# A change to a kernel

A Trainium2 kernel in Tile. Each change is traced through the code before it is run; then its result is given, and at the end why.

## The inputs

From the reference program:

~~~python
D_MODEL = 1024
BATCH = 1
SEQ = 2048
DEPTH = 1
GRID_W = 64
ATTN_HEADS = 8
HEAD_DIM = 64
ATTN_WIDTH = ATTN_HEADS * HEAD_DIM
WIN_ROWS = 8
WIN_COLS = 16
Q_COLS = 16
BAND_COLS = 2 * WIN_COLS
CONV_WIDTH = D_MODEL - ATTN_WIDTH
CONV_K = 31
IN_WIDTH = 3 * ATTN_WIDTH + 2 * CONV_WIDTH
N_EXPERTS = 16
EC_CAPACITY_FACTOR = 2
EXPERT_FF = 2048
NORM_EPS = 1e-6
kernel_name = "hybrid_natten_conformer_ec_moe_encoder"
_drawn_inputs = setup_inputs
def setup_inputs(seed: int = 0) -> dict:
    key = jax.random.key(seed)
    ks = jax.random.split(key, 20)
    f32 = jnp.float32
    nrm = lambda k, shape, scale: jax.random.normal(k, shape, f32) * scale
    gain = lambda k, shape: 1.0 + 0.02 * jax.random.normal(k, shape, f32)
    return {
        "x": jax.random.normal(ks[0], (BATCH, SEQ, D_MODEL), f32),
        "norm1_g": gain(ks[1], (DEPTH, D_MODEL)),
        "w_in": nrm(ks[2], (DEPTH, D_MODEL, IN_WIDTH), D_MODEL ** -0.5),
        "rpb": nrm(ks[3], (DEPTH, ATTN_HEADS, 2 * WIN_ROWS - 1, 2 * WIN_COLS - 1), 0.02),
        "conv_w": nrm(ks[4], (DEPTH, CONV_K, CONV_WIDTH), CONV_K ** -0.5),
        "conv_b": nrm(ks[5], (DEPTH, CONV_WIDTH), 0.02),
        "conv_ln_g": gain(ks[6], (DEPTH, CONV_WIDTH)),
        "conv_ln_b": nrm(ks[7], (DEPTH, CONV_WIDTH), 0.02),
        "attn_out_g": gain(ks[8], (DEPTH, ATTN_WIDTH)),
        "conv_out_g": gain(ks[9], (DEPTH, CONV_WIDTH)),
        "w_out": nrm(ks[10], (DEPTH, D_MODEL, D_MODEL), (2 * DEPTH * D_MODEL) ** -0.5),
        "norm2_g": gain(ks[11], (DEPTH, D_MODEL)),
        "w_router": nrm(ks[12], (DEPTH, D_MODEL, N_EXPERTS), D_MODEL ** -0.5),
        "w_gate": nrm(ks[13], (DEPTH, N_EXPERTS, D_MODEL, EXPERT_FF), D_MODEL ** -0.5),
        "w_up": nrm(ks[14], (DEPTH, N_EXPERTS, D_MODEL, EXPERT_FF), D_MODEL ** -0.5),
        "w_down": nrm(ks[15], (DEPTH, N_EXPERTS, EXPERT_FF, D_MODEL), (2 * DEPTH * EXPERT_FF) ** -0.5),
        "final_g": gain(ks[16], (D_MODEL,)),
    }
def setup_inputs(seed=0):
    import zlib
    import numpy as np
    out = dict(_drawn_inputs(seed))
    spreads = {}
    factors = {'norm1_g': 2.822,
     'rpb': 5.79,
     'conv_b': 3.305,
     'conv_ln_g': 4.918,
     'conv_ln_b': 5.644,
     'attn_out_g': 5.829,
     'conv_out_g': 5.747,
     'norm2_g': 5.831,
     'final_g': 2.859}
    for name, (base, spread) in spreads.items():
        noise = np.random.default_rng([zlib.crc32(name.encode()), seed]).standard_normal(out[name].shape)
        drawn = base * np.exp(spread * noise) if base else spread * noise
        out[name] = __import__('jax').numpy.asarray(drawn.astype(out[name].dtype))
    for name, factor in factors.items():
        out[name] = (out[name] * factor).astype(out[name].dtype)
    return out
~~~

## The kernel

This version passes the check below.

~~~python
from contextlib import ExitStack
import concourse.bass as bass
import concourse.tile as tile
from concourse import mybir
from concourse.masks import make_identity
from concourse._compat import with_exitstack
F32 = mybir.dt.float32
F32R = mybir.dt.float32r
BF16 = mybir.dt.bfloat16
I32 = mybir.dt.int32
AF = mybir.ActivationFunctionType
ALU = mybir.AluOpType
AX = mybir.AxisListType
P = 128
T = 2048
D = 1024
H = 8
E = 16
FF = 2048
CAP = 256
EPS = 1e-6
NEG = -1.0e30
BIG = 1024.0
EULER = 2.718281828459045
N_SLOTS = 22
NORM_POOL = 2
POOL_LO = 1
LAG = 9
RG = [(0, 0, 12), (1, 4, 16), (1, 12, 16), (2, 20, 12)]
RV_ROWS = [12, 16, 12]
CB = [(0, 0, 24), (1, 8, 32), (1, 24, 32), (2, 40, 24)]
CV_COLS = [24, 32, 24]
CBO = [0, 3, 1, 2]
TB_OFF = [0, 1920, 960]
TB_W = 3200
PV_G1, PV_CW, PV_CB, PV_OG = 0, 8, 132, 136
PV_N = 144
C_ONES, C_TRI, C_IOTA, C_BASE, C_AUX = 0, 128, 256, 512, 528
C_N = 528 + 32
@with_exitstack
def kernel_body(
    ctx: ExitStack,
    tc: tile.TileContext,
    x: bass.AP,
    xT: bass.AP,
    w_in: bass.AP,
    tb: bass.AP,
    pv: bass.AP,
    rows: bass.AP,
    w_router: bass.AP,
    w_out: bass.AP,
    w_gate: bass.AP,
    w_up: bass.AP,
    w_down: bass.AP,
    cst: bass.AP,
    out: bass.AP,
):
    nc = tc.nc
    ctx.enter_context(tc.manual_schedule())
    const = ctx.enter_context(tc.tile_pool(name="const", bufs=1))
    dram = ctx.enter_context(tc.tile_pool(name="dram", bufs=1, space=bass.MemoryType.DRAM))
    psum = ctx.enter_context(tc.tile_pool(name="psum", bufs=8, space=bass.MemoryType.PSUM))
    tiny = ctx.enter_context(tc.tile_pool(name="tiny", bufs=4))
    sm = ctx.enter_context(tc.tile_pool(name="sm", bufs=8))
    big = ctx.enter_context(tc.tile_pool(name="big", bufs=N_SLOTS))
    counter = [0]
    def uid(s):
        counter[0] += 1
        return f"{s}{counter[0]}"
    def slot(shape, dt=F32):
        return big.tile(shape, dt, tag="s", name=uid("s"))
    def e2(shape, dt=F32):
        return sm.tile(shape, dt, tag="e2", name=uid("e"))
    def col(n=1, dt=F32, tag="c"):
        return tiny.tile([P, n], dt, tag=f"{tag}{n}", name=uid("c"))
    def bank(shape, dt=F32):
        return psum.tile(shape, dt, tag="b", name=uid("b"))
    pe = [None]
    def mm(o, l, r, start, stop):
        pe[0] = nc.tensor.matmul(o, l, r, start=start, stop=stop)
    def tr(o, i, idt):
        pe[0] = nc.tensor.transpose(o, i, idt)
    def load(dst, src):
        i = nc.sync.dma_start(dst, src)
        tc.add_manual_dep(
            i.ins, pe[0].ins.name, mybir.DependencyInfo(mybir.DependencyClass.Sync, mybir.DependencyReason.DATA),
            reason="load order",
        )
    def mm3(o, lh, ll, rh, rl, start, stop):
        mm(o, lh, rh, start, False)
        mm(o, lh, rl, False, False)
        mm(o, ll, rh, False, stop)
    def split(hi, lo, src):
        nc.scalar.activation(hi, src, AF.Copy)
        nc.vector.tensor_tensor(lo, src, hi.bitcast(F32), op=ALU.subtract)
    ident = const.tile([P, P], F32, name="ident")
    make_identity(nc, ident)
    pv_sb = const.tile([P, PV_N], F32, tag="pv", name="pv_sb")
    nc.sync.dma_start(pv_sb, pv)
    nhalf = const.tile([P, 8], F32, name="nhalf")
    nc.gpsimd.memset(nhalf, -0.5)
    one = const.tile([P, 1], F32, name="one")
    nc.gpsimd.memset(one, 1.0)
    euler = const.tile([P, E], F32, name="euler")
    nc.gpsimd.memset(euler, EULER)
    def rsqrt_mean(ss, n, k=1, r=None):
        a = col(k)
        nc.vector.tensor_scalar(a, ss, 1.0 / n, EPS, op0=ALU.mult, op1=ALU.add)
        if r is None:
            r = col(k)
        nc.gpsimd.tensor_tensor(out=r, in0=a, in1=nhalf[:, :k], op=ALU.pow)
        return r
    qh_scr = dram.tile([H * 64, T], F32R, name="qh_scr")
    ql_scr = dram.tile([H * 64, T], F32R, name="ql_scr")
    kh_scr = dram.tile([H * 64, T], F32R, name="kh_scr")
    kl_scr = dram.tile([H * 64, T], F32R, name="kl_scr")
    v_scr = dram.tile([H, 4, 64, 8, P], F32R, name="v_scr")
    dw_scr = dram.tile([4, P, 4, 512], F32, name="dw_scr")
    y_scr = dram.tile([4, P, 4, 512], F32, name="y_scr")
    acc = dram.tile([T, D], F32, name="acc")
    h2_scr = dram.tile([T, D], F32, name="h2_scr")
    hT = []
    def load_xT(c):
        ts_ = []
        for dh in range(2):
            t = slot([P, 4, 512])
            nc.sync.dma_start(
                t, xT[dh * 512 : (dh + 1) * 512, c * 512 : (c + 1) * 512].rearrange("(a p) t -> p a t", p=P)
            )
            ts_.append(t)
        return ts_
    def load_x(c):
        ts_ = []
        for hf in range(2):
            t = slot([P, 2, D])
            r0 = c * 512 + hf * 256
            nc.sync.dma_start(t, x[r0 : r0 + 256, :].rearrange("(a p) d -> p a d", p=P))
            ts_.append(t)
        return ts_
    def norm_scale(xs):
        ms = col(4, tag="ms")
        for j in range(4):
            t = xs[j // 2][:, j % 2, :]
            nc.scalar.activation(t, t, AF.Square, accum_out=ms[:, j : j + 1])
        return rsqrt_mean(ms, D, 4)
    def spread(r):
        rb = bank([P, 512])
        for j in range(4):
            tr(rb[:, j * P : (j + 1) * P], r[:, j : j + 1].to_broadcast([P, P]), ident)
        return rb
    def norm_apply(c, xt, rb):
        parts = [(slot([P, 4, 512], F32R), slot([P, 4, 512], F32R)) for _ in xt]
        def rest(k):
            dh, bs = k // 2, slice(2 * (k % 2), 2 * (k % 2) + 2)
            hi, lo = parts[dh]
            eng = nc.gpsimd if k == POOL_LO and c else nc.vector
            eng.tensor_tensor(out=lo[:, bs], in0=xt[dh][:, bs], in1=hi[:, bs].bitcast(F32), op=ALU.subtract)
        for k in range(4):
            dh, b = divmod(k, 2)
            v = xt[dh]
            for a in range(2 * b, 2 * b + 2):
                g = pv_sb[:, PV_G1 + dh * 4 + a : PV_G1 + dh * 4 + a + 1]
                nc.vector.scalar_tensor_tensor(v[:, a, :], v[:, a, :], g, rb, op0=ALU.mult, op1=ALU.mult)
            bs = slice(2 * b, 2 * b + 2)
            nc.scalar.activation(parts[dh][0][:, bs], v[:, bs], AF.Copy)
            if k:
                rest(k - 1)
        rest(3)
        hT.append(parts)
    def load_w(*cols):
        raw = const.tile([P, 8, 256], F32, tag="ab", name=uid("raw"))
        n = 256 // len(cols)
        for s, f0 in enumerate(cols):
            nc.sync.dma_start(
                raw[:, :, s * n : (s + 1) * n], w_in[:, f0 : f0 + n].rearrange("(d p) f -> p d f", p=P)
            )
        return raw
    def split_w(raw, s, eng=None):
        w = slot([P, 2, 8, P], F32R)
        v = raw[:, :, s * P : (s + 1) * P]
        nc.scalar.activation(w[:, 0], v, AF.Copy)
        (eng or nc.gpsimd).tensor_tensor(out=w[:, 1], in0=v, in1=w[:, 0].bitcast(F32), op=ALU.subtract)
        return w
    def proj(ps, w, c, permute=False):
        for d in range(8):
            rh, rl = hT[c][d // 4][0][:, d % 4, :], hT[c][d // 4][1][:, d % 4, :]
            if permute:
                rh = rh.rearrange("p (r b c) -> p b r c", r=8, b=4)
                rl = rl.rearrange("p (r b c) -> p b r c", r=8, b=4)
            mm3(ps, w[:, 0, d, :], w[:, 1, d, :], rh, rl, d == 0, d == 7)
    fill, later = [], []
    now, credit = [0], [0.0]
    def pump(t):
        now[0] += t
        credit[0] += t
        while fill and credit[0] >= fill[0][0]:
            cost, f = fill.pop(0)
            credit[0] -= cost
            f()
        if not fill:
            credit[0] = 0.0
        while later and later[0][0] <= now[0]:
            later.pop(0)[1]()
    def conv_block(i, u):
        a = slot([P, T])
        tap_w = lambda k: pv_sb[:, PV_CW + i * 31 + k : PV_CW + i * 31 + k + 1]
        def first():
            nc.vector.tensor_scalar(
                a, u, tap_w(15), pv_sb[:, PV_CB + i : PV_CB + i + 1], op0=ALU.mult, op1=ALU.add
            )
        def tap(k):
            sh = k - 15
            s, e = max(0, -sh), T - max(0, sh)
            nc.vector.scalar_tensor_tensor(
                a[:, s:e], u[:, s + sh : e + sh], tap_w(k), a[:, s:e], op0=ALU.mult, op1=ALU.add
            )
        def to_tokens(b):
            ps = bank([P, 4, P])
            for j in range(4):
                tr(ps[:, j, :], a[:, (b * 4 + j) * P : (b * 4 + j + 1) * P], ident)
            st = e2([P, 4, P])
            nc.scalar.activation(st, ps, AF.Copy)
            nc.scalar.dma_start(dw_scr[b, :, :, i * P : (i + 1) * P], st)
        def finish():
            for b in range(4):
                later.append((now[0] + LAG + 4 * b, lambda b=b: to_tokens(b)))
        return [(1.3, first)] + [(2.3, lambda k=k: tap(k)) for k in range(31) if k != 15] + [(0, finish)]
    def a_or_g(w, c):
        ps = bank([P, 512])
        proj(ps, w, c)
        return ps
    def gate_a(i, u, wa, wg, c, between=None):
        pg = a_or_g(wg, c)
        sg = e2([P, 512])
        nc.scalar.activation(sg, pg, AF.Sigmoid)
        if between:
            between()
        pa = a_or_g(wa, c)
        nc.vector.tensor_tensor(u[:, c * 512 : (c + 1) * 512], pa, sg, op=ALU.mult)
    def q_part(b, w, c):
        ps = bank([P, 512])
        proj(ps, w, c, permute=True)
        hi, lo = e2([P, 512], F32R), e2([P, 512], F32R)
        nc.scalar.activation(hi, ps, AF.Copy, scale=0.125)
        nc.vector.scalar_tensor_tensor(lo, ps, 0.125, hi.bitcast(F32), op0=ALU.mult, op1=ALU.subtract)
        cs = slice(c * 512, (c + 1) * 512)
        nc.sync.dma_start(qh_scr[b * P : (b + 1) * P, cs].bitcast(F32), hi.bitcast(F32))
        nc.sync.dma_start(ql_scr[b * P : (b + 1) * P, cs].bitcast(F32), lo.bitcast(F32))
    def k_part(b, w, c):
        ps = bank([P, 512])
        proj(ps, w, c)
        hi, lo = e2([P, 512], F32R), e2([P, 512], F32R)
        split(hi, lo, ps)
        cs = slice(c * 512, (c + 1) * 512)
        nc.sync.dma_start(kh_scr[b * P : (b + 1) * P, cs].bitcast(F32), hi.bitcast(F32))
        nc.sync.dma_start(kl_scr[b * P : (b + 1) * P, cs].bitcast(F32), lo.bitcast(F32))
    def v_part(hh, wh, wl, t):
        c, j = divmod(t, 4)
        ps = bank([P, 256])
        for d in range(8):
            lh = hT[c][d // 4][0][:, d % 4, j * P : (j + 1) * P]
            ll = hT[c][d // 4][1][:, d % 4, j * P : (j + 1) * P]
            mm3(ps, lh, ll, wh[:, d, :], wl[:, d, :], d == 0, d == 7)
        st = e2([P, 4, P], F32R)
        parts = st.rearrange("p (a b) (k d) -> p a (b k) d", b=2, k=2)
        split(parts[:, :, 0::3], parts[:, :, 1:3], ps.rearrange("p (a b d) -> p a b d", a=2, b=2))
        r0 = 2 * (t % 2)
        nc.scalar.dma_start(
            v_scr[hh * 4 : (hh + 1) * 4, r0 : r0 + 2, :, t // 2, :].rearrange("h r c d -> (r c) h d").bitcast(F32),
            st.bitcast(F32),
        )
    heads = {}
    tbs, vts = {}, {}
    def load_qk(h):
        qt = slot([P, T], F32R)
        hs = slice(h * 64, (h + 1) * 64)
        for scr, o in ((qh_scr, (h % 2) * 64), (ql_scr, (1 - h % 2) * 64)):
            load(qt[o : o + 64].bitcast(F32), scr[hs].bitcast(F32))
        kh = slot([P, T], F32R)
        load(kh.bitcast(F32), kh_scr[hs].bitcast(F32).unsqueeze(0).to_broadcast([2, 64, T]))
        heads[h] = [qt, kh, None]
    def load_kl(h):
        if h % 2 == 0:
            kl = slot([P, T], F32R)
            load(kl.bitcast(F32), kl_scr[h * 64 : (h + 2) * 64, :].bitcast(F32))
        else:
            kl = heads[h - 1][2]
        heads[h][2] = kl
    def load_v(h, k):
        vt = slot([P, 2, 8, P], F32R)
        for j, cb in enumerate(CBO[2 * k : 2 * k + 2]):
            _, c0, ncol = CB[cb]
            load(vt[: 4 * ncol, j].bitcast(F32), v_scr[h, :, c0 : c0 + ncol].bitcast(F32))
            vts[h, cb] = vt[:, j]
    def load_tb(h, k):
        o, w = ((0, TB_OFF[1]), (TB_OFF[1], TB_W - TB_OFF[1]))[k]
        t = slot([P, w])
        load(t, tb[h, :, o : o + w])
        tbs[h, k] = t
    jobs = [("q", 1), ("a", 1), ("q", 2), ("q", 3), ("a", 2), ("k", 0), ("k", 1), ("a", 3), ("k", 2), ("k", 3), ("v", 0), ("v", 1)]
    ws, raws = {}, {}
    def fetch(n):
        kind, i = jobs[n]
        if kind == "a":
            raws[n] = load_w(2048 + i * P, 1536 + i * P)
        elif kind == "v":
            raws[n] = load_w(1024 + i * 256)
        elif i % 2 == 0:
            raws[n] = raws[n + 1] = load_w(512 * (kind == "k") + i * P)
    def prepare(n):
        kind, i = jobs[n]
        raw = raws.pop(n)
        if kind == "v":
            wh, wl = slot([P, 8, 256], F32R), slot([P, 8, 256], F32R)
            nc.scalar.activation(wh, raw, AF.Copy)
            nc.gpsimd.tensor_tensor(out=wl, in0=raw, in1=wh.bitcast(F32), op=ALU.subtract)
            ws[n] = (wh, wl)
        elif kind == "a":
            ws[n] = [split_w(raw, 0), split_w(raw, 1)]
        else:
            ws[n] = [split_w(raw, i % 2)]
    xs, xts = {}, {}
    xs[0] = load_x(0)
    raw = load_w(2048, 1536)
    xts[0] = load_xT(0)
    r = norm_scale(xs[0])
    rb = spread(r)
    wg, wa = split_w(raw, 0, nc.vector), split_w(raw, 1, nc.vector)
    raw = load_w(0)
    xs[1], xts[1] = load_x(1), load_xT(1)
    norm_apply(0, xts[0], rb)
    xs[2], xts[2] = load_x(2), load_xT(2)
    wq, raws[0] = split_w(raw, 0), raw
    u = slot([P, T])
    for c in range(4):
        if c < 3:
            r = norm_scale(xs[c + 1])
        gate_a(0, u, wa, wg, c)
        if c < 3:
            rb = spread(r)
            norm_apply(c + 1, xts[c + 1], rb)
            if c == 0:
                xs[3], xts[3] = load_x(3), load_xT(3)
        if c == 3:
            prepare(0)
        q_part(0, wq, c)
    fill += conv_block(0, u)
    for n, (kind, i) in enumerate(jobs):
        if n + 1 < len(jobs):
            fetch(n + 1)
        w = ws.pop(n)
        if kind == "a":
            u = slot([P, T])
        for c in range(4):
            if c == 2 and n + 1 < len(jobs):
                prepare(n + 1)
            if kind == "a":
                gate_a(i, u, w[1], w[0], c)
                pump(9.4)
            elif kind == "v":
                if i == 1 and c == 3:
                    break
                for t in range(4):
                    v_part(i, *w, c * 4 + t)
                    pump(2.5)
                if i == 1:
                    if c == 0:
                        load_qk(0)
                        load_kl(0)
                    elif c == 1:
                        load_tb(0, 0)
                        load_tb(0, 1)
                        load_v(0, 0)
            else:
                (q_part if kind == "q" else k_part)(i, w[0], c)
                pump(4.4)
        if kind == "a":
            fill += conv_block(i, u)
    attn = [slot([P, T]) for _ in range(4)]
    ys, ymv, wo = {}, {}, {}
    def conv_load(c):
        ys[c] = slot([P, 4, 512])
        ymv[c] = col(8, tag="mv")
        load(ys[c], dw_scr[c])
    def conv_stats(c, t):
        bst = col(6, tag="bs")
        nc.vector.bn_stats(bst, ys[c][:, t])
        nc.vector.bn_aggr(ymv[c][:, 2 * t : 2 * t + 2], bst)
    def conv_rstd(c):
        ymv[c, "r"] = rsqrt_mean(ymv[c].rearrange("p (r k) -> p r k", k=2)[:, :, 1], 1.0, 4)
    def conv_norm(c, t):
        y = ys[c][:, t]
        nc.vector.tensor_scalar(
            y, y, ymv[c][:, 2 * t : 2 * t + 1], ymv[c, "r"][:, t : t + 1], op0=ALU.subtract, op1=ALU.mult
        )
        nc.gpsimd.tensor_tensor(out=y, in0=y, in1=ln_gb[:, 0], op=ALU.mult)
        nc.gpsimd.tensor_tensor(out=y, in0=y, in1=ln_gb[:, 1], op=ALU.add)
    def conv_store(c):
        nc.gpsimd.dma_start(y_scr[c], ys[c])
    def wo_load(b):
        raw = slot([P, 2, D])
        load(raw, w_out[b * 256 : (b + 1) * 256, :].rearrange("(e p) f -> p e f", p=P))
        wo[b] = [None, None, raw]
    def wo_lead(b, s, k):
        if wo[b][0] is None:
            wo[b][0:2] = slot([P, 2, D], F32R), slot([P, 2, D], F32R)
        hi, lo, raw = (v[:, s, k * 512 : (k + 1) * 512] for v in wo[b])
        nc.gpsimd.tensor_scalar(hi, raw, pv_sb[:, PV_OG + b * 2 + s : PV_OG + b * 2 + s + 1], None, op0=ALU.mult)
    def wo_rest(b, s, k):
        hi, lo, raw = (v[:, s, k * 512 : (k + 1) * 512] for v in wo[b])
        g = pv_sb[:, PV_OG + b * 2 + s : PV_OG + b * 2 + s + 1]
        nc.vector.scalar_tensor_tensor(lo, raw, g, hi.bitcast(F32), op0=ALU.mult, op1=ALU.subtract)
    tiles = [(h, cb, rg) for h in range(H) for cb in CBO for rg in range(4)]
    st_p, st_ps, pts, sums, outs = {}, {}, {}, {}, {}
    def scores(i):
        h, cb, rg = tiles[i]
        cv, c0, ncol = CB[cb]
        rv, r0, nr = RG[rg]
        if rg == 0:
            sums[h, cb] = (col(4, tag="nm"), col(4, tag="rs"))
        bt = tbs[h, cv % 2]
        boff = TB_OFF[cv] % TB_OFF[1] + sum(RV_ROWS[:rv]) * ncol
        n = nr * ncol
        qt, kh, kl = heads[h]
        off = (h % 2) * 64
        qs = slice((rg * 4 + cb) * P, (rg * 4 + cb + 1) * P)
        ps = bank([P, 512])
        khv = kh.rearrange("p (r c) -> p r c", c=64)[:, r0 : r0 + nr, c0 : c0 + ncol]
        klv = kl.rearrange("p (r c) -> p r c", c=64)[off : off + 64, r0 : r0 + nr, c0 : c0 + ncol]
        mm(ps[:, :n], qt[:, qs], khv, True, False)
        mm(ps[:, :n], qt[off : off + 64, qs], klv, False, True)
        nm, rs_ = sums[h, cb]
        s = e2([P, 512])
        nc.vector.tensor_tensor_reduce(
            out=s[:, :n], in0=ps[:, :n], in1=bt[:, boff : boff + n], scale=-1.0, scalar=3.0e38,
            op0=ALU.add, op1=ALU.min, accum_out=nm[:, rg : rg + 1],
        )
        nc.scalar.activation(
            s[:, :n], s[:, :n], AF.Exp, bias=nm[:, rg : rg + 1], scale=-1.0, accum_out=rs_[:, rg : rg + 1]
        )
        st_p[i] = s
    def normed(i):
        h, cb, rg = tiles[i]
        n = RG[rg][2] * CB[cb][2]
        s, rs_ = st_p[i], sums[h, cb][1]
        ri = col(1, tag="ri")
        nc.vector.reciprocal(ri, rs_[:, rg : rg + 1])
        eng = nc.gpsimd if i % NORM_POOL else nc.vector
        eng.tensor_scalar(s[:, :n], s[:, :n], ri, None, op0=ALU.mult)
    def places(v, rg):
        if rg == 0:
            return v[:, 0:5:2].unsqueeze(1)
        if rg == 3:
            return v[:, 11:16:2].unsqueeze(1)
        return v[:, 3 + (rg - 1) * 4 : 9 + (rg - 1) * 4].rearrange("p (a b) q -> p a b q", a=2)[:, :, 0::2]
    def transposes(i):
        h, cb, rg = tiles[i]
        nk = 4 * CB[cb][2]
        nch = RG[rg][2] // 4
        s = st_p.pop(i)
        ps = bank([P, 4, P])
        for c in range(nch):
            tr(ps[:nk, c], s[:, c * nk : (c + 1) * nk], ident)
        if rg == 0:
            pts[h, cb] = (slot([P, 16, P], F32R), slot([P, 16, P], F32R))
        hi, lo = (places(v[:nk], rg) for v in pts[h, cb])
        src = ps[:nk, :nch].rearrange("p (a b) q -> p a b q", b=nch // hi.shape[1])
        nc.scalar.activation(hi, src, AF.Copy)
        st_ps[i] = (hi, lo, src)
    def rests(i):
        hi, lo, src = st_ps.pop(i)
        nc.vector.tensor_tensor(lo, src, hi.bitcast(F32), op=ALU.subtract)
    def values(i):
        h, cb, k = tiles[i]
        nk = 4 * CB[cb][2]
        if k == 0:
            outs[h, cb] = bank([P, 4, P])
        o, vt = outs[h, cb], vts[h, cb]
        for g in ((0, 1, 2), (3, 4), (5, 6), (7,))[k]:
            r0, nr = ((0, 1), (0, 2), (0, 2), (1, 2), (1, 2), (2, 2), (2, 2), (3, 1))[g]
            at = 15 if g == 7 else 2 * g
            for p, part in enumerate(pts[h, cb]):
                nc_mm = nc.tensor.matmul(
                    o[:, r0 : r0 + nr], vt[:nk, g], part[:nk, at : at + nr],
                    start=g == 0 and p == 0, stop=g == 7 and p == 1, skip_group_check=True,
                )
                pe[0] = nc_mm
        if k == 3:
            del pts[h, cb]
            a = (h % 2) * 64
            mine, rest = slice(a, a + 64), slice(64 - a, 128 - a)
            t = e2([P, 4, P])
            nc.scalar.activation(t[mine], o[rest], AF.Copy)
            dst = attn[h // 2][mine].rearrange("p (r b c) -> p r b c", b=4, c=16)[:, :, cb]
            ov, tv = (v[mine].rearrange("p g (r c) -> p (g r) c", c=16) for v in (outs.pop((h, cb)), t))
            nc.vector.tensor_tensor(dst, ov, tv, op=ALU.add)
    gains = const.tile([P, 2 * D], F32, tag="ab", name="gains")
    nc.scalar.dma_start(gains, rows[0:2048].partition_broadcast(P))
    ln_gb, g2 = gains[:, 0:D].rearrange("p (a d) -> p a d", a=2), gains[:, D : 2 * D]
    wr = const.tile([P, 8, E], F32, name="wr")
    nc.scalar.dma_start(wr, w_router.rearrange("p (d e) -> p d e", d=8))
    aff = const.tile([P, 16, E], F32, name="aff")
    ranorm, rcnorm = (const.tile([P, 16], F32, name=n) for n in ("ranorm", "rcnorm"))
    ma, mc, ym, yr, xm, hts, r2s, exs, ara = {}, {}, {}, {}, {}, {}, {}, {}, {}
    def stage_x(t):
        xm[t] = slot([P, 2, D])
        nc.sync.dma_start(xm[t][:, 0], x[t * P : (t + 1) * P, :])
    def stage_y(t):
        ym[t] = e2([P, 512])
        nc.sync.dma_start(ym[t], y_scr[t // 4, :, t % 4])
    def stage_z(t):
        nc.scalar.activation(ym[t], ym[t], AF.Silu)
        junk = e2([P, 512])
        ss = col(2, tag="ys")
        nc.scalar.activation(junk, ym[t], AF.Square, accum_out=ss[:, 0:1])
        yr[t] = rsqrt_mean(ss[:, 0:1], 512, r=rcnorm[:, t : t + 1])
    def stage_a(u):
        ts_ = slice(u * 256, (u + 1) * 256)
        m = slot([P, 2, 4, 256], F32R)
        for b in range(4):
            nc.scalar.activation(m[:, 0, b], attn[b][:, ts_], AF.Copy)
            nc.vector.tensor_tensor(m[:, 1, b], attn[b][:, ts_], m[:, 0, b].bitcast(F32), op=ALU.subtract)
        for t in range(2):
            ma[2 * u + t] = m[:, :, :, t * P : (t + 1) * P]
    def stage_q(t):
        sq = e2([P, 4, P])
        for b in range(4):
            nc.scalar.activation(sq[:, b], attn[b][:, t * P : (t + 1) * P], AF.Square)
        ps = bank([P, 2])
        for b in range(4):
            mm(ps[:, 0:1], sq[:, b], one, b == 0, b == 3)
        ara[t] = rsqrt_mean(ps[:, 0:1], 512, r=ranorm[:, t : t + 1])
    def stage_b(t):
        y = ym.pop(t)
        if t % 2 == 0:
            m = slot([P, 2, 2, 4, P], F32R)
            mc[t], mc[t + 1] = m[:, 0], m[:, 1]
        m = mc[t]
        ps = bank([P, 4, P])
        for j in range(4):
            tr(ps[:, j, :], y[:, j * P : (j + 1) * P], ident)
        split(m[:, 0], m[:, 1], ps)
    def stage_c(t, n, first=0):
        ns = slice(n * 512, (n + 1) * 512)
        for part in range(2):
            ps = bank([P, 512])
            for e in range(4):
                wh, wl = wo[(0 if part else 2) + e // 2][0:2]
                lh, ll = (v[:, k, e] for v in ((ma if part else mc)[t],) for k in range(2))
                mm3(ps, lh, ll, wh[:, e % 2, ns], wl[:, e % 2, ns], e == 0, e == 3)
            if part == 0 and n == 0:
                stage_q(t)
            nc.vector.scalar_tensor_tensor(
                xm[t][:, 0, ns], ps, (ara if part else yr)[t], xm[t][:, 0, ns], op0=ALU.mult, op1=ALU.add
            )
        if n:
            ss = col(2, tag="ss")
            nc.scalar.activation(xm[t][:, 1], xm[t][:, 0], AF.Square, accum_out=ss[:, 0:1])
            r2s[t] = rsqrt_mean(ss[:, 0:1], D)
    def stage_h(t):
        xt = xm[t]
        nc.sync.dma_start(acc[t * P : (t + 1) * P, :], xt[:, 0])
        nc.vector.scalar_tensor_tensor(xt[:, 1], xt[:, 0], r2s.pop(t), g2, op0=ALU.mult, op1=ALU.mult)
        nc.sync.dma_start(h2_scr[t * P : (t + 1) * P, :], xt[:, 1])
    def stage_d(t):
        xt = xm.pop(t)
        if t % 2 == 0:
            hts[t] = slot([P, 2, 8, P])
            hts[t + 1] = hts[t][:, 1]
            hts[t] = hts[t][:, 0]
        ht = hts[t]
        for b in range(2):
            ps = bank([P, 4, P])
            for j in range(4):
                tr(ps[:, j, :], xt[:, 1, (b * 4 + j) * P : (b * 4 + j + 1) * P], ident)
            if b == 0:
                nc.scalar.activation(ht[:, 0:4], ps, AF.Copy)
            else:
                nc.vector.tensor_copy(ht[:, 4:8], ps)
    def stage_r(t):
        ht = hts.pop(t)
        lg = bank([P, E])
        for d in range(8):
            mm(lg, ht[:, d], wr[:, d, :], d == 0, d == 7)
        mx = col()
        nc.vector.tensor_reduce(mx, lg, axis=AX.X, op=ALU.max)
        ex = col(E, tag="ex")
        nc.vector.tensor_scalar(ex, lg, mx, None, op0=ALU.subtract)
        nc.gpsimd.tensor_tensor(out=ex, in0=euler, in1=ex, op=ALU.pow)
        exs[t] = ex
    def stage_s(t):
        ex = exs.pop(t)
        sx = col()
        nc.vector.tensor_reduce(sx, ex, axis=AX.X, op=ALU.add)
        rx = col()
        nc.vector.reciprocal(rx, sx)
        nc.vector.tensor_scalar(aff[:, t, :], ex, rx, None, op0=ALU.mult)
    row0, rk, wins = [], [], {}
    def stage_k(t):
        if t == 0:
            row0.append(slot([P, 16, P]))
            rk.append(bank([P, 16]))
            mm(rk[0], ones16, zero16, True, False)
        a = aff[:, t, 0:1]
        ps = bank([P, P])
        tr(ps, a.to_broadcast([P, P]), ident)
        row = row0[0][:, t]
        nc.scalar.activation(row, ps, AF.Copy)
        w = []
        for k in range((t + 7) // 8):
            n = min(8, t - 8 * k)
            g = e2([P, 8, P], BF16)
            nc.vector.tensor_scalar(
                g[:, :n], row0[0][:, 8 * k : 8 * k + n], a, None, op0=ALU.is_lt, op1=ALU.add,
                accum_out=cnt[:, t, k : k + 1],
            )
            w += [g[:, j] for j in range(n)]
        eq, g = e2([P, P]), e2([P, P], BF16)
        nc.vector.scalar_tensor_tensor(eq, row, a, tri, op0=ALU.is_equal, op1=ALU.mult)
        nc.vector.scalar_tensor_tensor(g, row, a, eq, op0=ALU.is_lt, op1=ALU.add)
        wins[t] = w + [g]
    def stage_l(t):
        for j, g in enumerate(wins.pop(t)):
            mm(rk[0][:, j : j + 1], g, ones16[:, 0:1], False, j == t == 15)
    NT_ = len(tiles)
    LS, LT = 6, 2
    beside = {}
    def on(i, *fs):
        beside.setdefault(i, []).extend(fs)
    for c in range(4):
        o = 12 * c
        on(o, lambda c=c: conv_load(c))
        for t in range(4):
            on(o + 7 + t, lambda c=c, t=t: conv_stats(c, t))
            on(o + 12 + t, lambda c=c, t=t: conv_norm(c, t))
        on(o + 10, lambda c=c: conv_rstd(c))
        on(o + 16, lambda c=c: conv_store(c))
    for b in range(4):
        on((58, 66, 90, 106)[b], lambda b=b: wo_load(b))
        for n in range(4):
            i = (68, 76, 98, 114)[b] + (2 * n if b < 3 else n)
            on(i, lambda b=b, n=n: wo_lead(b, n // 2, n % 2))
            on(i + 2, lambda b=b, n=n: wo_rest(b, n // 2, n % 2))
    on(112, lambda: stage_y(0), lambda: stage_y(1))
    on(119, lambda: stage_x(0))
    on(121, lambda: stage_x(1))
    on(120, lambda: stage_y(2))
    on(124, lambda: stage_z(0))
    on(125, lambda: stage_z(1))
    on(127, lambda: stage_b(0))
    for i in range(-LS, NT_):
        if -4 <= i < 0:
            v_part(1, *w, 16 + i)
            pump(100)
        if 0 <= i + LT < NT_:
            transposes(i + LT)
        j = i + LS
        if j < NT_:
            h, k = divmod(j, 16)
            if k == 3:
                load_v(h, 1)
            if h + 1 < H:
                if k == 3:
                    load_qk(h + 1)
                if k == 5:
                    load_kl(h + 1)
                if k == 8:
                    load_tb(h + 1, 0)
                if k == 13:
                    load_v(h + 1, 0)
            if h and k == 0:
                load_tb(h, 1)
            scores(j)
        if 0 <= j - 1 < NT_:
            normed(j - 1)
        if 0 <= i + LT < NT_:
            rests(i + LT)
        if i >= 0:
            values(i)
        for f in beside.pop(i, []):
            f()
    stage_a(0)
    cs_t = e2([P, 512])
    nc.sync.dma_start(cs_t, cst[:, 0:512])
    small = const.tile([P, 2 * PV_N], BF16, tag="pv", name="small")
    nc.vector.tensor_copy(small[:, 0 : 2 * P], cs_t[:, C_ONES : C_ONES + 2 * P])
    ones16, tri = small[:, 0:P], small[:, P : 2 * P]
    levels = const.tile([P, 15], I32, name="levels")
    nc.vector.tensor_copy(levels, cs_t[:, C_IOTA + 1 : C_IOTA + 16])
    zero16 = small[:, 2 * P : 2 * P + 16]
    nc.vector.memset(zero16, 0.0)
    cnt = const.tile([P, 16, 2], F32, name="cnt")
    nc.vector.memset(cnt, 0.0)
    def gate_parts(ts_, e0, g):
        rest = e2([P, 16, g])[:, ts_]
        av = aff[:, ts_, e0 : e0 + g]
        gv = [aux[:, ts_, e0 : e0 + g, 2 + k] for k in range(3)]
        nc.vector.tensor_copy(gv[0], av)
        nc.vector.tensor_tensor(rest, av, gv[0], op=ALU.subtract)
        nc.vector.tensor_copy(gv[1], rest)
        nc.vector.tensor_tensor(gv[2], rest, gv[1], op=ALU.subtract)
    def route(e0, g, bits):
        thr = const.tile([P, g], I32, name=uid("thr"))
        state = {}
        steps = []
        def begin():
            nc.vector.memset(thr, 0)
        def offer(b, nb):
            k = (1 << nb) - 1
            lv = tiny.tile([P, k], I32, tag=f"lv{e0}", name=uid("lv"), bufs=1)
            nc.vector.tensor_scalar(lv, levels[:, :k], b, None, op0=ALU.logical_shift_left)
            cand = tiny.tile([P, k, g], I32, tag=f"cand{e0}", name=uid("cd"), bufs=1)
            nc.vector.tensor_tensor(
                cand, thr[:, :].unsqueeze(1).to_broadcast([P, k, g]), lv[:, :].unsqueeze(2).to_broadcast([P, k, g]),
                op=ALU.bitwise_or,
            )
            ge = e2([P, k, g, 16], BF16)
            nc.vector.tensor_tensor(
                ge, aff[:, :, e0 : e0 + g].rearrange("p t e -> p e t").unsqueeze(1).to_broadcast([P, k, g, 16]),
                cand.bitcast(F32).unsqueeze(3).to_broadcast([P, k, g, 16]), op=ALU.is_ge,
            )
            red = tiny.tile([P, k, g], BF16, tag=f"red{e0}", name=uid("rd"), bufs=2)
            with nc.allow_low_precision("counts up to 16"):
                nc.vector.tensor_reduce(red, ge, axis=AX.X, op=ALU.add)
            state["red"] = red
        def count(b, nb):
            tot = bank([P, (1 << nb) - 1, g])
            mm(tot, ones16, state["red"], True, True)
            state["tot"] = tot
        def take(b, nb):
            k = (1 << nb) - 1
            kf = tiny.tile([P, k, g], F32, tag=f"kf{e0}", name=uid("kf"), bufs=1)
            nc.vector.tensor_scalar(kf, state["tot"], CAP - 0.5, None, op0=ALU.is_ge)
            keep = tiny.tile([P, g], I32, tag=f"kp{e0}", name=uid("kp"), bufs=1)
            with nc.allow_low_precision("counts up to 15"):
                nc.vector.tensor_reduce(keep, kf.rearrange("p k g -> p g k"), axis=AX.X, op=ALU.add)
            nc.vector.scalar_tensor_tensor(thr, keep, b, thr, op0=ALU.logical_shift_left, op1=ALU.bitwise_or)
        b = 30
        prev = None
        while b:
            nb = min(bits, b)
            b -= nb
            def step(b=b, nb=nb, prev=prev):
                if prev is None:
                    begin()
                else:
                    take(*prev)
                offer(b, nb)
            steps.append((step, lambda b=b, nb=nb: count(b, nb)))
            prev = (b, nb)
        av = aff[:, :, e0 : e0 + g]
        def choose():
            take(*prev)
            sel = e2([P, 2, 17, g], BF16)
            state["sel"] = sel
            for k, op in ((0, ALU.is_gt), (1, ALU.is_equal)):
                nc.vector.tensor_tensor(
                    sel[:, k, 0:16], av, thr.bitcast(F32).unsqueeze(1).to_broadcast([P, 16, g]), op=op,
                )
            nc.vector.memset(sel[:, :, 16], 0.0)
        def before():
            sel = state["sel"]
            pre = bank([P, 2, 17, g])
            mm(pre, tri, sel, True, False)
            for t in range(16):
                mm(
                    pre[:, :, t + 1 : 17], ones16, sel[:, :, t].unsqueeze(2).to_broadcast([P, 2, 16 - t, g]),
                    False, t == 15,
                )
            state["pre"] = pre
        def place():
            sel, pre = state["sel"], state["pre"]
            ngt = tiny.tile([P, g], F32, tag=f"ngt{e0}", name=uid("ng"), bufs=1)
            nc.vector.tensor_copy(ngt, pre[:, 0, 16])
            pg, pe_, ke = e2([P, 16, g]), e2([P, 16, g]), e2([P, 16, g])
            nc.vector.scalar_tensor_tensor(pg, pre[:, 0, 0:16], -BIG, sel[:, 0, 0:16], op0=ALU.add, op1=ALU.mult)
            nc.vector.tensor_tensor(pe_, pre[:, 1, 0:16], ngt[:, :].unsqueeze(1).to_broadcast([P, 16, g]), op=ALU.add)
            nc.vector.scalar_tensor_tensor(ke, pe_, float(CAP), sel[:, 1, 0:16], op0=ALU.is_lt, op1=ALU.mult)
            nc.vector.scalar_tensor_tensor(pe_, pe_, -BIG, ke, op0=ALU.add, op1=ALU.mult)
            nc.vector.scalar_tensor_tensor(slots[:, :, e0 : e0 + g], pg, BIG, pe_, op0=ALU.add, op1=ALU.add)
            gate_parts(slice(0, 16), e0, g)
        return steps + [(choose, before), (place, lambda: None)]
    ids, gates, hot = {}, {}, {}
    def one_hot(e, ts_):
        if e not in hot:
            hot[e] = slot([P, 16, 256], BF16)
        for t in ts_:
            nc.vector.tensor_scalar(hot[e][:, t], iota, slots[:, t, e : e + 1], None, op0=ALU.is_equal)
    def make_list(e):
        oh = hot.pop(e)
        lp = bank([P, 2, 8])
        for hf in range(2):
            for t in range(16):
                mm(lp[:, hf, 0:5], oh[:, t, hf * P : (hf + 1) * P], aux[:, t, e, :], t == 0, t == 15)
        ls = col(12, tag="ls")
        l3 = ls.rearrange("p (h k) -> p h k", h=2)
        nc.vector.tensor_copy(l3[:, :, 0:5], lp[:, :, 0:5])
        idx = [col(1, I32, tag="idx") for _ in range(2)]
        for hf in range(2):
            nc.vector.scalar_tensor_tensor(
                idx[hf], l3[:, hf, 0:1], float(P), l3[:, hf, 1:2], op0=ALU.mult, op1=ALU.add
            )
        gt = col(2, tag="gt")
        nc.vector.tensor_tensor(gt, l3[:, :, 3], l3[:, :, 4], op=ALU.add)
        nc.vector.tensor_tensor(gt, gt, l3[:, :, 2], op=ALU.add)
        ids[e], gates[e] = idx, gt
    xs_raw, xsT = {}, {}
    def gather_rows(dst, src, idx):
        for hf in range(2):
            nc.gpsimd.indirect_dma_start(
                out=dst[:, hf, :], out_offset=None, in_=src,
                in_offset=bass.IndirectOffsetOnAxis(ap=idx[hf][:, :1], axis=0),
            )
    def gather(e):
        xs_raw[e] = slot([P, 2, D])
        gather_rows(xs_raw[e], h2_scr[:, :], ids[e])
    def turn(e, b):
        if b == 0:
            xsT[e] = (slot([P, 8, 256], F32R), slot([P, 8, 256], F32R))
        hi, lo = xsT[e]
        ps = bank([P, 2, 256])
        for hf in range(2):
            for j in range(2):
                d = b * 2 + j
                tr(ps[:, j, hf * P : (hf + 1) * P], xs_raw[e][:, hf, d * P : (d + 1) * P], ident)
        split(hi[:, b * 2 : b * 2 + 2], lo[:, b * 2 : b * 2 + 2], ps)
    raw_w, hl_w = {}, {}
    def load_part(u, part):
        e, k = divmod(u, 8)
        fs = slice(k * 256, (k + 1) * 256)
        if part < 2:
            raw = slot([P, 8, 256])
            load(raw, (w_gate, w_up)[part][e][:, fs].rearrange("(d p) f -> p d f", p=P))
        else:
            raw = slot([P, 2, D])
            load(raw, w_down[e][fs, :].rearrange("(c p) m -> p c m", p=P))
        raw_w[u, part] = raw
    def split_part(u, part, k):
        if k == 0:
            shape = [P, 8, 256] if part < 2 else [P, 2, D]
            hl_w[u, part] = (slot(shape, F32R), slot(shape, F32R))
        split(*(v.rearrange("p a b -> p (a b)")[:, k * 1024 : (k + 1) * 1024] for v in (*hl_w[u, part], raw_w[u, part])))
        if k == 1 and 0 < u < NU - 2:
            load_part(u + 2, part)
    hid = {}
    accs = {}
    def up_chunk(e, j):
        u = e * 8 + j // 2
        xh, xl = xsT[e]
        fs = slice((j % 2) * P, (j % 2 + 1) * P)
        ps = bank([P, 2, 256])
        for i in range(2):
            wh, wl = hl_w[u, i]
            for d in range(8):
                mm3(ps[:, i], wh[:, d, fs], wl[:, d, fs], xh[:, d], xl[:, d], d == 0, d == 7)
        return ps
    def act_chunk(e, j, ps):
        s = e2([P, 256])
        nc.scalar.activation(s, ps[:, 0], AF.Silu)
        nc.vector.tensor_tensor(s, s, ps[:, 1], op=ALU.mult)
        h = e2([P, 2, 256], F32R)
        split(h[:, 0], h[:, 1], s)
        hid[e, j] = h
    def down_chunk(e, j):
        if j == 0:
            accs[e] = [bank([P, 512]) for _ in range(4)]
        h = hid.pop((e, j))
        wh, wl = hl_w[e * 8 + j // 2, 2]
        for m in range(2):
            ms = slice(m * P, (m + 1) * P)
            for n in range(2):
                ns = slice(n * 512, (n + 1) * 512)
                mm3(
                    accs[e][m * 2 + n], h[:, 0, ms], h[:, 1, ms], wh[:, j % 2, ns], wl[:, j % 2, ns],
                    j == 0, j == 15,
                )
    def finish_expert(e):
        eo = slot([P, 2, D])
        for m in range(2):
            for n in range(2):
                dst = eo[:, m, n * 512 : (n + 1) * 512]
                g = gates[e][:, m : m + 1]
                if n == 0:
                    nc.scalar.activation(dst, accs[e][m * 2 + n], AF.Copy, scale=g)
                else:
                    nc.vector.tensor_scalar(dst, accs[e][m * 2 + n], g, None, op0=ALU.mult)
            nc.gpsimd.indirect_dma_start(
                out=acc[:, :], out_offset=bass.IndirectOffsetOnAxis(ap=ids[e][m][:, :1], axis=0),
                in_=eo[:, m, :], in_offset=None, compute_op=ALU.add,
            )
    NU = E * 8
    order = [(p_, k) for p_ in range(3) for k in range(2)]
    for t in range(0, 16):
        if t + 3 < 16:
            stage_y(t + 3)
        if t + 1 < 16:
            stage_b(t + 1)
        if t % 2 == 1 and t < 15:
            stage_a((t + 1) // 2)
        if t >= 1:
            stage_h(t - 1)
        if t + 2 < 16:
            stage_z(t + 2)
        if t >= 2:
            stage_s(t - 2)
        stage_c(t, 0)
        if t >= 1:
            stage_d(t - 1)
        if t + 2 < 16:
            stage_x(t + 2)
        if t >= 2:
            stage_k(t - 2)
        stage_c(t, 1)
        if t >= 1:
            stage_r(t - 1)
        if t >= 2:
            stage_l(t - 2)
        if t >= 11:
            load_part(*((0, 0), (0, 1), (0, 2), (1, 0), (1, 1))[t - 11])
    base = e2([P, 48])
    nc.sync.dma_start(base, cst[:, C_BASE : C_BASE + 48])
    load_part(1, 2)
    stage_h(15)
    tables = const.tile([P, 4 * D], BF16, tag="ab", name="tables")
    iota = tables[:, 0:256]
    aux = tables[:, 256 : 256 + 16 * E * 5].rearrange("p (t e k) -> p t e k", t=16, e=E)
    slots = tables[:, 256 + 16 * E * 5 : 256 + 16 * E * 7].bitcast(F32).rearrange("p (t e) -> p t e", e=E)
    stage_s(14)
    stage_d(15)
    nc.vector.tensor_copy(iota, cs_t[:, C_IOTA : C_IOTA + 256])
    nc.vector.tensor_copy(
        aux[:, :, :, 0:2], base[:, 16:48].rearrange("p (t k) -> p t k", k=2).unsqueeze(2).to_broadcast([P, 16, E, 2]),
    )
    stage_k(14)
    gate_parts(slice(0, 15), 0, 1)
    stage_r(15)
    stage_l(14)
    split_part(0, 0, 0)
    split_part(0, 0, 1)
    stage_s(15)
    stage_k(15)
    stage_l(15)
    c0 = col(16, tag="ct")
    nc.vector.tensor_tensor(c0, cnt[:, :, 0], cnt[:, :, 1], op=ALU.add)
    nc.vector.tensor_tensor(c0, base[:, 0:16], c0, op=ALU.subtract)
    nc.vector.tensor_tensor(slots[:, :, 0], c0, rk[0], op=ALU.add)
    one_hot(0, range(16))
    gate_parts(slice(15, 16), 0, 1)
    make_list(0)
    gather(0)
    for p_, k in order[2:]:
        split_part(0, p_, k)
    for b in range(4):
        turn(0, b)
    for part in range(3):
        load_part(2, part)
    todo, early = {}, {}
    def at(j, f, when=todo):
        when.setdefault(j, []).append(f)
    def steps_at(j, steps):
        for k, (f, g) in enumerate(steps):
            at(j + k, f)
            at(j + k + 1, g, early)
    steps_at(0, route(1, 1, 4))
    steps_at(10, route(2, E - 2, 2))
    fin = {}
    def final_load(t):
        y = slot([P, 2, D])
        nc.sync.dma_start(y[:, 0], acc[t * P : (t + 1) * P, :])
        fin[t] = y
    def final_norm(t):
        y = fin[t]
        ss = col(2, tag="ss")
        nc.scalar.activation(y[:, 1], y[:, 0], AF.Square, accum_out=ss[:, 0:1])
        fin[t, "r"] = rsqrt_mean(ss[:, 0:1], D)
    def final_store(t):
        y = fin.pop(t)
        nc.vector.scalar_tensor_tensor(y[:, 1], y[:, 0], fin.pop((t, "r")), last["fg"], op0=ALU.mult, op1=ALU.mult)
        nc.sync.dma_start(out[t * P : (t + 1) * P, :], y[:, 1])
    last = {}
    def last_begin():
        last["fg"] = slot([P, D])
        nc.sync.dma_start(last["fg"], rows[T : T + D].partition_broadcast(P))
        last["mine"] = slot([P, 2, D])
        gather_rows(last["mine"], acc[:, :], ids[E - 1])
    for e in range(1, E):
        j = (e - 1) * 16 + {1: 9, 2: 10}.get(e, 4)
        at(j, lambda e=e: one_hot(e, range(8)))
        at(j + 1, lambda e=e: one_hot(e, range(8, 16)))
        at(j + 2, lambda e=e: make_list(e))
        at(j + 2, lambda e=e: gather(e))
        for b in range(4):
            at(e * 16 - 2 + b // 2, lambda e=e, b=b: turn(e, b))
    at((E - 1) * 16 + 1, last_begin)
    for t in range(16):
        j = (E - 1) * 16 + 2 + t * 3 // 4
        at(j, lambda t=t: final_load(t))
        at(j + 1, lambda t=t: final_norm(t))
        at(j + 2, lambda t=t: final_store(t))
    for jj in range(E * 16 + 1):
        e, j = divmod(jj, 16)
        u = jj // 2
        ps = up_chunk(e, j) if e < E else None
        for f in early.pop(jj, []):
            f()
        if e < E:
            act_chunk(e, j, ps)
        if jj:
            down_chunk(*divmod(jj - 1, 16))
            if j == 0 and e < E:
                finish_expert(e - 1)
        if e == E:
            break
        for f in todo.pop(jj, []):
            f()
        if u + 1 < NU:
            for p_, k in order[(j % 2) * 3 : (j % 2) * 3 + 3]:
                split_part(u + 1, p_, k)
    e = E - 1
    mine, fg = last["mine"], last["fg"]
    res = slot([P, 2, D])
    for m in range(2):
        ss = col(2, tag="fs")
        for n in range(2):
            ns = slice(n * 512, (n + 1) * 512)
            nc.vector.scalar_tensor_tensor(
                mine[:, m, ns], accs[e][m * 2 + n], gates[e][:, m : m + 1], mine[:, m, ns], op0=ALU.mult, op1=ALU.add
            )
        nc.scalar.activation(res[:, m], mine[:, m], AF.Square, accum_out=ss[:, 0:1])
        r = rsqrt_mean(ss[:, 0:1], D)
        nc.vector.scalar_tensor_tensor(res[:, m], mine[:, m], r, fg, op0=ALU.mult, op1=ALU.mult)
        nc.gpsimd.indirect_dma_start(
            out=out, out_offset=bass.IndirectOffsetOnAxis(ap=ids[e][m][:, :1], axis=0),
            in_=res[:, m, :], in_offset=None,
        )
_ARGS = [
    "x", "xT", "w_in", "tb", "pv", "rows", "w_router", "w_out", "w_gate", "w_up", "w_down", "cst",
]
def _bias_index():
    import numpy as np
    none = 15 * 31
    out = np.full((P, TB_W), none, np.int64)
    qr, qc = np.divmod(np.arange(P), 16)
    for cv, ncol in enumerate(CV_COLS):
        cb, c0 = ((0, 0), (1, 8), (3, 40))[cv]
        off = TB_OFF[cv]
        for rv, nr in enumerate(RV_ROWS):
            rg, r0 = ((0, 0), (1, 4), (3, 20))[rv]
            q_r, q_c = (rg * 8 + qr)[:, None, None], (cb * 16 + qc)[:, None, None]
            k_r, k_c = (r0 + np.arange(nr))[None, :, None], (c0 + np.arange(ncol))[None, None, :]
            rs = np.clip(q_r - 4, 0, 24)
            cs = np.clip(q_c - 8, 0, 48)
            ok = (k_r >= rs) & (k_r < rs + 8) & (k_c >= cs) & (k_c < cs + 16)
            at = (k_r - q_r + 7) * 31 + (k_c - q_c + 15)
            out[:, off : off + nr * ncol] = np.where(ok, at, none).reshape(P, -1)
            off += nr * ncol
    return out
def _constants():
    import numpy as np
    p = np.arange(P)
    cst = np.zeros((P, C_N), np.float32)
    cst[:, C_ONES : C_ONES + P] = 1
    cst[:, C_TRI : C_TRI + P] = p[:, None] < p[None, :]
    cst[:, C_IOTA : C_IOTA + 256] = np.arange(256)
    cst[:, C_BASE : C_BASE + 16] = np.arange(16) * P
    for t in range(16):
        cst[:, C_AUX + 2 * t] = t
        cst[:, C_AUX + 2 * t + 1] = p
    return cst
def _layout(inputs):
    import numpy as np
    a = {k: np.asarray(v) for k, v in inputs.items()}
    x = a["x"][0]
    rpb = np.concatenate([a["rpb"][0].reshape(H, -1), np.full((H, 1), NEG, np.float32)], axis=1)
    by_part = lambda v: v.reshape(-1, P).T
    pv = np.concatenate(
        [
            by_part(a["norm1_g"][0]),
            a["conv_w"][0].reshape(31, 4, P).transpose(2, 1, 0).reshape(P, 124),
            by_part(a["conv_b"][0]),
            by_part(a["attn_out_g"][0]),
            by_part(a["conv_out_g"][0]),
        ],
        axis=1,
    )
    res = {
        "x": x,
        "xT": x.T,
        "w_in": a["w_in"][0],
        "tb": rpb[:, _bias_index()],
        "pv": pv,
        "rows": np.concatenate([a["conv_ln_g"][0], a["conv_ln_b"][0], a["norm2_g"][0], a["final_g"]]),
        "w_router": a["w_router"][0].reshape(8, P, E).transpose(1, 0, 2).reshape(P, 8 * E),
        "w_out": a["w_out"][0],
        "w_gate": a["w_gate"][0],
        "w_up": a["w_up"][0],
        "w_down": a["w_down"][0],
        "cst": _constants(),
    }
    return {k: np.ascontiguousarray(v) for k, v in res.items()}
def kernel(**inputs):
    import concourse.bacc as _bacc
    import concourse.tile as _tile
    from concourse import mybir as _mybir
    from concourse.bass_utils import run_bass_kernel_spmd as _run
    nc = _bacc.Bacc("TRN2", target_bir_lowering=False, num_devices=1)
    laid = _layout(inputs)
    arrays, args = {}, []
    for name in _ARGS:
        v = laid[name]
        arrays[f"in_{name}_dram"] = v
        args.append(nc.dram_tensor(f"in_{name}_dram", v.shape, _mybir.dt.from_np(v.dtype), kind="ExternalInput").ap())
    args.append(nc.dram_tensor("out_0_dram", (T, D), _mybir.dt.float32, kind="ExternalOutput").ap())
    with _tile.TileContext(nc) as tc:
        kernel_body(tc, *args)
    r = _run(nc, [arrays], core_ids=[0])
    return r.results[0]["out_0_dram"].reshape(1, T, D)
~~~

## The check

Each version is built for the chip and then run in the instruction-level simulator with its race detector on. The run must end, and the outputs must be finite and agree with the reference within bounds. A version can fail by a data race, a semaphore race, a deadlock, NaN or inf, wrong values, a read of memory that it has not written, or a refusal by the build. The simulator fills memory that was never written with NaN and refuses most reads of bytes that still belong to an earlier tile. Tile gives a tile its slot at its first write; tiles of one tag take their slots in the order in which the code first writes them, while other ready work may be reordered; a deadlock over slots is found when the kernel is built. The race detector takes semaphore waits and drains, with what follows from them, as order. Queue order serves between TensorE's matmuls and transposes, except in the row-tile case below; on another engine it does not order a compute instruction's write after an earlier compute instruction's read, whatever the distance. It also counts as data races, when nothing orders them, two engines on one PSUM bank and 32-partition quadrant, reads included; two matmuls from different row tiles of one tiling mode into one bank and quadrant; and two Pool instructions in which different Q7 cores both read or both write the same 16 partitions, the cores being counted from each operand's start partition. A wait on an engine's compute instruction covers its earlier compute instructions. Most reads of SBUF or PSUM bytes last written under another tensor's name are refused, padding included.

## Change 1, to the kernel above

~~~diff
--- before.py
+++ after.py
@@ -280,11 +280,8 @@
         load(kh.bitcast(F32), kh_scr[hs].bitcast(F32).unsqueeze(0).to_broadcast([2, 64, T]))
         heads[h] = [qt, kh, None]
     def load_kl(h):
-        if h % 2 == 0:
-            kl = slot([P, T], F32R)
-            load(kl.bitcast(F32), kl_scr[h * 64 : (h + 2) * 64, :].bitcast(F32))
-        else:
-            kl = heads[h - 1][2]
+        kl = slot([P, T], F32R)
+        load(kl.bitcast(F32), kl_scr[h * 64 : (h + 1) * 64].bitcast(F32).unsqueeze(0).to_broadcast([2, 64, T]))
         heads[h][2] = kl
     def load_v(h, k):
         vt = slot([P, 2, 8, P], F32R)
@@ -422,13 +419,12 @@
         boff = TB_OFF[cv] % TB_OFF[1] + sum(RV_ROWS[:rv]) * ncol
         n = nr * ncol
         qt, kh, kl = heads[h]
-        off = (h % 2) * 64
         qs = slice((rg * 4 + cb) * P, (rg * 4 + cb + 1) * P)
         ps = bank([P, 512])
         khv = kh.rearrange("p (r c) -> p r c", c=64)[:, r0 : r0 + nr, c0 : c0 + ncol]
-        klv = kl.rearrange("p (r c) -> p r c", c=64)[off : off + 64, r0 : r0 + nr, c0 : c0 + ncol]
+        klv = kl.rearrange("p (r c) -> p r c", c=64)[:, r0 : r0 + nr, c0 : c0 + ncol]
         mm(ps[:, :n], qt[:, qs], khv, True, False)
-        mm(ps[:, :n], qt[off : off + 64, qs], klv, False, True)
+        mm(ps[:, :n], qt[:, qs], klv, False, True)
         nm, rs_ = sums[h, cb]
         s = e2([P, 512])
         nc.vector.tensor_tensor_reduce(
@@ -635,10 +631,10 @@
             on(o + 12 + t, lambda c=c, t=t: conv_norm(c, t))
         on(o + 10, lambda c=c: conv_rstd(c))
         on(o + 16, lambda c=c: conv_store(c))
-    for b in range(4):
-        on((58, 66, 90, 106)[b], lambda b=b: wo_load(b))
+    for k, b in enumerate((2, 3, 0, 1)):
+        on((98, 106, 112, 118)[k], lambda b=b: wo_load(b))
         for n in range(4):
-            i = (68, 76, 98, 114)[b] + (2 * n if b < 3 else n)
+            i = (104, 109, 115, 121)[k] + n
             on(i, lambda b=b, n=n: wo_lead(b, n // 2, n % 2))
             on(i + 2, lambda b=b, n=n: wo_rest(b, n // 2, n % 2))
     on(112, lambda: stage_y(0), lambda: stage_y(1))
~~~

### Trace

1. The diff, hunk by hunk.
 - `load_kl`: every head now takes its own slot of pool `big`, tag `s`. It reads rows `h*64:(h+1)*64` of `kl_scr`, broadcast twice over 128 partitions.
 - `scores`: `off` goes, `klv` covers all partitions, and the second `mm` uses `qt[:, qs]`. It touches one PSUM bank of tag `b`.
 - `beside`: the `wo` loads run in the order 2, 3, 0, 1 at i = 98, 106, 112, 118. Leads start at 104, 109, 115, 121 with step 1, and each rest comes two later. These touch `wo[b]`, three slots of tag `s` each.

2. Does the new product compute the same scores? For h = 0, `load_qk` puts `qh` at partitions 0..63 and `ql` at 64..127. For h = 1 they are swapped. `kl` now holds the same 64 rows in both halves, so `qt[:, qs]` against `klv` gives qh·kl + ql·kl. The old form gave qh·kl alone. The first `mm` gives qh·kh + ql·kh. The sum is the full product, with the small ql·kl term added, for h = 0, h = 1 and h = 7 alike. The values move nearer to exact.

3. Are the operands legal, and who writes their bytes? `kl` is `[P, T]` F32R and its load writes 2 × 64 rows. That is the same source form as the `kh` load, from a DRAM tile of the same shape. The last head reads rows 448:512 of 512, inside the scratch. Each row is 8 KiB and the source has only 128 rows, so the 65,535-descriptor limit in the Trainium skill's DMA page is far away. The broadcast repeats only the source; each destination byte is named once. `k_part` writes `kl_scr` in jobs that precede the first load, and Tile tracks the DRAM dependency. The scores output spans at most 16·32 = 512 fp32, one bank.

4. Does the matmul pair keep its accumulation? The first has `start=True` over `ps[:, :n]`, and the second adds onto the same columns and partitions. Both now use all 128 rows, so no narrower row tile writes into this bank. TensorE issue order suffices for two matmuls of one tile position. The bank's reader is the Vector reduce, which waits through Tile.

5. Is a stale `heads[h-1][2]` needed anywhere? Only `load_kl` used it, and `scores` takes `heads[h]`. `load_kl(h+1)` runs at k = 5 and `scores` of that head starts eleven iterations later. Head 0's load precedes the loop.

6. Can the extra `kl` exhaust the 22 slots early? At j = 5, i = -1, `load_kl(1)` follows `v_part` t = 15, the last read of hT[3] and the value weights, and also follows `pump(100)`, which empties the convolution work. Live then: q/k/kl of heads 0 and 1 (6), bias tiles 2, v tiles 2, one `pts` pair 2. That is 12. At i = 36..40 two `ys` tiles live: attn 2, q/k/kl 6, bias 2, v at most 3, pts at most 4, ys 2, a total of 19. Room remains.

7. Does the middle of the late schedule fit? A `pts` pair is first written at i ≡ 2 mod 4 and the older pair is last read at i ≡ 3, so four are live between.
 - i = 98: attn 3, q/k/kl 6, bias 2, v 2, pts 4, raw 1 = 18. attn[3] makes 19 at i = 99.
 - i = 103: `load_v(7, 0)` comes before `values(103)`, so v is 3. Total 4+6+2+3+4+1 = 20.
 - i = 104: v 2, pts 2, wo 3 = 19.
 - i = 106: head 6's q/k/kl are done (last score at j = 111, i = 105). 4+3+2+2+4+4 = 19.
 - i = 109: the rest n = 3 of block 2 is registered before block 3's first lead, so its raw tile is freed first. wo is 2+3 = 5, and the total is 4+3+2+3+2+5 = 19.
 - i = 110 and 111: pts 4 gives 21.

8. Does the end fit?
 - i = 112: block 0's raw tile: 4+3+2+2+2+6 = 19.
 - i = 114: bias 1, pts 4: 4+3+1+2+4+6 = 20. Block 3's last rest then frees its raw tile.
 - i = 115: `values(115)` drops a pts pair before the lead: 4+3+1+2+2+7 = 19.
 - i = 118: 4 attn, 3 q/k/kl, 1 bias, v(7,0) and v(7,1), 4 pts, wo 2+2+3, then block 1's raw tile makes 22, exactly the pool size.

9. Is anything first written between that 22nd slot and the next release? At i = 119, `transposes(121)` is not rg 0, and j = 125 is k = 13 of head 7, where `h + 1 < H` is false. `values(119)` then frees a pts pair and v(7,0), leaving 19. Only after that, in `beside`, comes `stage_x(0)`, making 20. At 120 block 0's raw goes: 19. At 121 the last score frees four tiles, and two leads' tiles and `xm[1]` give 4+1+2+9+2 = 18. At 122 pts 4 makes 20. The 22 is full but never exceeded, so no slot cycle forms.

10. Are the `wo` steps still ordered by data? Block 2: load 98, leads 104..107, rests 106..109. Block 3: load 106, leads 109..112, rests 111..114. Block 0: 112, 115..118, 117..120. Block 1: 118, 121..124, 123..126. All end before `stage_c(0, 0)` reads `wo`. The pool writes `hi` and Vector reads it through Tile's semaphores. The lead loads take `b` by default argument, and `k` is used at registration only. `pv_sb` is last read at 126, before `small` takes tag `pv` after the loop.

11. Does the handover to the later phase change? After i = 127: attn 4, wo 8, xm 2, one `mc` tile, all pts and v gone. That is 15, and `stage_a(0)` makes 16. The same tiles are held whatever the order of blocks, so nothing downstream gains a holder. The `e2` and PSUM counts gain no tile either.

12. Weighing. The riskiest new access is the first write of block 1's raw tile at i = 118, which takes the last of 22 slots; `values(119)` coming before `stage_x(0)` closes it. The doubled `kl` matches both halves of `qt`, and every moved `wo` step keeps its data order. No fault is found, and the version is expected to pass.

Verdict before the run: it passes the check (chance of passing: 92 in 100).

### Result

The version passed the check. It also gave the right result on a Trainium2 chip.

## Why change 1 passed

A near version deadlocked:

~~~text
DeadlockException: Deadlock detected!
Tile s994_5865 (needed by I-5911, InstTensorScalarPtr from kernel.py::409) is waiting for a slot of tag 's' of pool 'big' (bufs=22); all of that tag's slots are held by s325_3270, s326_3271, s327_3272, s328_3273, s808_5164, s809_5165, s856_5351, s857_5352, s860_5362, s861_5365, s874_5412, s920_5593, s937_5660, s943_5678, s955_5729, s956_5732, s957_5735, s970_5780, s985_5843, s986_5844, s987_5846, s993_5864.
If the tiles on a line above must be live at the same time, raise bufs= for their tag or give some of them another tag.
  line 1110, in kernel: with _tile.TileContext(nc) as tc:
~~~

From that version to this one:

~~~diff
--- before.py
+++ after.py
@@ -632,8 +632,8 @@
         on(o + 10, lambda c=c: conv_rstd(c))
         on(o + 16, lambda c=c: conv_store(c))
-    for b in range(4):
-        on((58, 66, 90, 106)[b], lambda b=b: wo_load(b))
+    for k, b in enumerate((2, 3, 0, 1)):
+        on((98, 106, 112, 118)[k], lambda b=b: wo_load(b))
         for n in range(4):
-            i = (68, 76, 98, 114)[b] + (2 * n if b < 3 else n)
+            i = (104, 109, 115, 121)[k] + n
             on(i, lambda b=b, n=n: wo_lead(b, n // 2, n % 2))
             on(i + 2, lambda b=b, n=n: wo_rest(b, n // 2, n % 2))
~~~

The change gives each odd head its own `kl` slot, so two heads' q, k and `kl` hold six of the 22 slots while `load_qk(h + 1)` overlaps head h. What keeps this safe is the line `on((98, 106, 112, 118)[k], ...)` with leads at 104, 109, 115, 121.

The near version kept the old places. Counting names shows s808, s809, s856, s857 as the hi and lo of blocks 0 and 1, s943 as block 2's raw tile, s993 as its hi, and s994 as its lo. That lo is first written by `wo_rest` at i = 100. At that point attn holds 4, heads 6 and 7 hold 6, bias 2, v 2, one `pts` pair 2, and wo 6: exactly 22. The releases come later in program order, the next being `values(103)`, which reads what `rests(103)` writes; under `manual_schedule` that write stands behind the waiting `wo_rest` on Vector, so the build finds a deadlock. The deciding rule, a slot at first write in code order, is the checker's; the message shows the held set.

In the passing version wo holds only one raw tile at i = 100, for 17 in all. The new peak is i = 118: attn 4, head 7's 3, bias 1, v 2, pts 4, wo 7, plus block 1's raw, exactly 22. `values(119)` then frees three before `stage_x(0)` asks for one.

The trace in hindsight. Steps 8 and 9 decided it: the exact 22 at i = 118 and the release in `values(119)`. All but one of the false numbers come from giving lo its slot at the lead; `wo_rest` writes it first, two iterations later, as waiting s994 beside held s993 shows. Step 7: "wo 3 = 19" at 104 is 18; "the total is 4+3+2+3+2+5=19" at 109 is 18; "gives 21" at 110 is 20. The other one is also in step 7: "attn[3] makes 19 at i = 99" is 17, because the matmuls of `values(99)` read the older pts pair for the last time before attn[3] is first written. Step 8: "4+3+1+2+2+7 = 19" at 115 is 18. Step 9: "two leads' tiles" at 121 is one lead writing only hi, so 17, and 122 gives 19, not 20. All are overcounts, so the verdict stands. The run settles the slot doubt, and the added ql·kl product passed both simulator and chip.

To carry over. When a change gives a shared tile its own slot in a full pool, recount the live tiles at each first write through the crowded span, and place each tile at the instruction that first writes it, not where it is named.
